# Gated-delta-rule decay: cumulative gate sums taken relative to the middle of each 128-token chunk, through an extra triangular constant matrix

A Trainium2 kernel in raw Bass, reviewed for correctness before it was run.

## The reference

~~~python
import jax, jax.numpy as jnp
from jax import lax
import numpy as np
D_MODEL = 1024
BATCH = 1
SEQ = 1024
DEPTH = 1
ATTN_HEAD_DIM = 64
ATTN_HEADS_PER_GROUP = 4
ATTN_GROUPS = ((128, 1), (512, 4), (2048, 16))
N_ATTN_GROUPS = 3
ATTN_HEADS = ATTN_HEADS_PER_GROUP * N_ATTN_GROUPS
ATTN_WIDTH = ATTN_HEADS * ATTN_HEAD_DIM
ATTN_OUT_WIDTH = ATTN_HEADS_PER_GROUP * ATTN_HEAD_DIM
ATTN_BLOCK = 128
DN_HEADS = 4
DN_HEAD_DIM = 128
DN_WIDTH = DN_HEADS * DN_HEAD_DIM
DN_CONV = 4
DN_CHUNK = 64
D_FF = 2816
FFN_CONV = 3
NORM_EPS = 1e-6
IN_SIZES = (ATTN_WIDTH, ATTN_WIDTH, ATTN_WIDTH,
            3 * DN_WIDTH,
            DN_HEADS, DN_HEADS,
            DN_WIDTH,
            D_MODEL, D_MODEL)
IN_WIDTH = sum(IN_SIZES)
kernel_name = "hybrid_dilated_attn_gated_deltanet_convglu"
def rms_norm(x, w):
    x32 = x.astype(jnp.float32)
    y = x32 * lax.rsqrt(jnp.mean(x32 * x32, axis=-1, keepdims=True) + NORM_EPS)
    return (y * w.astype(jnp.float32)).astype(x.dtype)
def l2_norm(x):
    return x * lax.rsqrt(jnp.sum(x * x, axis=-1, keepdims=True) + NORM_EPS)
def causal_dwconv(x, w):
    K = w.shape[0]
    S = x.shape[1]
    xp = jnp.pad(x, ((0, 0), (K - 1, 0), (0, 0)))
    return sum(xp[:, j:j + S] * w[j] for j in range(K))
def dilated_window_attention(q, k, v, window, dilation):
    B, S, H, Dh = q.shape
    span = window // dilation
    L = S // dilation
    nb = -(-L // ATTN_BLOCK)
    Lp = nb * ATTN_BLOCK
    Bp = B * dilation
    def to_blocks(t):
        t = t.astype(jnp.float32).reshape(B, L, dilation, H, Dh).transpose(0, 2, 1, 3, 4)
        t = t.reshape(Bp, L, H, Dh)
        t = jnp.pad(t, ((0, 0), (0, Lp - L), (0, 0), (0, 0)))
        return t.reshape(Bp, nb, ATTN_BLOCK, H, Dh)
    qb, kb, vb = to_blocks(q), to_blocks(k), to_blocks(v)
    def band_keys(t):
        prev = jnp.pad(t[:, :-1], ((0, 0), (1, 0), (0, 0), (0, 0), (0, 0)))
        return jnp.concatenate([prev, t], axis=2)
    kw, vw = band_keys(kb), band_keys(vb)
    s = jnp.einsum('bnqhd,bnkhd->bnhqk', qb, kw) * (Dh ** -0.5)
    blk = jnp.arange(nb)[:, None] * ATTN_BLOCK
    qpos = blk + jnp.arange(ATTN_BLOCK)[None, :]
    kpos = blk - ATTN_BLOCK + jnp.arange(2 * ATTN_BLOCK)[None, :]
    rel = qpos[:, :, None] - kpos[:, None, :]
    valid = (rel >= 0) & (rel <= span) & (kpos[:, None, :] >= 0)
    s = jnp.where(valid[None, :, None], s, -jnp.inf)
    m = jnp.max(s, axis=-1, keepdims=True)
    p = jnp.exp(s - m)
    den = jnp.sum(p, axis=-1)
    o = jnp.einsum('bnhqk,bnkhd->bnqhd', p, vw) / jnp.swapaxes(den, 2, 3)[..., None]
    lse = jnp.swapaxes(m[..., 0] + jnp.log(den), 2, 3)
    o = o.reshape(Bp, Lp, H, Dh)[:, :L].reshape(B, dilation, L, H, Dh)
    o = o.transpose(0, 2, 1, 3, 4).reshape(B, S, H, Dh)
    lse = lse.reshape(Bp, Lp, H)[:, :L].reshape(B, dilation, L, H)
    lse = lse.transpose(0, 2, 1, 3).reshape(B, S, H)
    return o, lse
def gated_delta_rule_chunked(q, k, v, g, beta):
    B, S, H, dk = q.shape
    dv = v.shape[-1]
    C = DN_CHUNK
    N = S // C
    def chunk(t):
        return t.reshape(B, N, C, H, -1).transpose(0, 3, 1, 2, 4)
    qc, kc, vc = chunk(q), chunk(k), chunk(v)
    gc = jnp.cumsum(g.reshape(B, N, C, H).transpose(0, 3, 1, 2), axis=-1)
    bc = beta.reshape(B, N, C, H).transpose(0, 3, 1, 2)[..., None]
    kb, vb = kc * bc, vc * bc
    incl = jnp.tril(jnp.ones((C, C), dtype=bool))
    strict = jnp.tril(jnp.ones((C, C), dtype=bool), -1)
    decay = jnp.exp(jnp.where(incl, gc[..., :, None] - gc[..., None, :], -jnp.inf))
    M = jnp.where(strict, jnp.einsum('bhncd,bhnjd->bhncj', kb, kc) * decay, 0.0)
    A = jnp.eye(C, dtype=jnp.float32) + M
    rhs = jnp.concatenate([vb, kb * jnp.exp(gc)[..., None]], axis=-1)
    uw = lax.linalg.triangular_solve(A, rhs, left_side=True, lower=True, unit_diagonal=True)
    u, w = uw[..., :dv], uw[..., dv:]
    qk = jnp.einsum('bhncd,bhnjd->bhncj', qc, kc) * decay
    q_dec = qc * jnp.exp(gc)[..., None]
    k_dec = kc * jnp.exp(gc[..., -1:] - gc)[..., None]
    g_last = jnp.exp(gc[..., -1])
    def step(state, inp):
        u_i, w_i, qk_i, qd_i, kd_i, gl_i = inp
        v_new = u_i - jnp.einsum('bhcd,bhde->bhce', w_i, state)
        o_i = (jnp.einsum('bhcd,bhde->bhce', qd_i, state)
               + jnp.einsum('bhcj,bhje->bhce', qk_i, v_new))
        state = state * gl_i[..., None, None] + jnp.einsum('bhcd,bhce->bhde', kd_i, v_new)
        return state, o_i
    xs = tuple(jnp.moveaxis(t, 2, 0) for t in (u, w, qk, q_dec, k_dec, g_last))
    state0 = jnp.zeros((B, H, dk, dv), dtype=jnp.float32)
    _, o = lax.scan(step, state0, xs)
    return o.transpose(1, 0, 3, 2, 4).reshape(B, S, H, dv)
def hybrid_mixer(xn, w_in, dn_conv_w, dn_a_log, dn_dt_bias, dn_onorm_w, w_pa, w_pb, w_o):
    B, S, _ = xn.shape
    proj = xn @ w_in
    split_at = [int(i) for i in np.cumsum(IN_SIZES)[:-1]]
    aq, ak, av, dqkv, dbeta, da, dz, gate_a, gate_b = jnp.split(proj, split_at, axis=-1)
    hs = (B, S, N_ATTN_GROUPS, ATTN_HEADS_PER_GROUP, ATTN_HEAD_DIM)
    aq, ak, av = aq.reshape(hs), ak.reshape(hs), av.reshape(hs)
    outs, lses = [], []
    for gi, (window, dilation) in enumerate(ATTN_GROUPS):
        o_g, lse_g = dilated_window_attention(aq[:, :, gi], ak[:, :, gi], av[:, :, gi], window, dilation)
        outs.append(o_g)
        lses.append(lse_g)
    alpha = jax.nn.softmax(jnp.stack(lses, axis=0), axis=0)
    o_a = jnp.sum(alpha[..., None] * jnp.stack(outs, axis=0), axis=0)
    o_a = o_a.reshape(B, S, ATTN_OUT_WIDTH).astype(xn.dtype)
    dqkv = jax.nn.silu(causal_dwconv(dqkv, dn_conv_w)).astype(jnp.float32)
    dq, dk, dv = jnp.split(dqkv, 3, axis=-1)
    hd = (B, S, DN_HEADS, DN_HEAD_DIM)
    dq = l2_norm(dq.reshape(hd)) * (DN_HEAD_DIM ** -0.5)
    dk = l2_norm(dk.reshape(hd))
    dv = dv.reshape(hd)
    beta = jax.nn.sigmoid(dbeta.astype(jnp.float32))
    g = -jnp.exp(dn_a_log.astype(jnp.float32)) * jax.nn.softplus(
        da.astype(jnp.float32) + dn_dt_bias.astype(jnp.float32))
    o_b = gated_delta_rule_chunked(dq, dk, dv, g, beta)
    o_b = rms_norm(o_b, dn_onorm_w) * jax.nn.silu(dz.astype(jnp.float32).reshape(hd))
    o_b = o_b.reshape(B, S, DN_WIDTH).astype(xn.dtype)
    y = jax.nn.sigmoid(gate_a) * (o_a @ w_pa) + jax.nn.sigmoid(gate_b) * (o_b @ w_pb)
    return y @ w_o
def conv_glu_ffn(xn, w_up, conv_w, conv_b, w_down):
    h = causal_dwconv(xn @ w_up, conv_w) + conv_b
    gate, val = jnp.split(h, 2, axis=-1)
    return (jax.nn.silu(gate) * val) @ w_down
def setup_inputs(seed: int = 0) -> dict:
    key = jax.random.key(seed)
    ks = jax.random.split(key, 20)
    f32 = jnp.float32
    def nrm(k, shape, scale):
        return jax.random.normal(k, shape, f32) * scale
    dt = jnp.exp(jax.random.uniform(ks[5], (DEPTH, DN_HEADS), f32)
                 * (jnp.log(0.1) - jnp.log(0.001)) + jnp.log(0.001))
    return {
        "x": nrm(ks[0], (BATCH, SEQ, D_MODEL), 1.0),
        "norm1_w": 1.0 + nrm(ks[1], (DEPTH, D_MODEL), 0.02),
        "w_in": nrm(ks[2], (DEPTH, D_MODEL, IN_WIDTH), D_MODEL ** -0.5),
        "dn_conv_w": nrm(ks[3], (DEPTH, DN_CONV, 3 * DN_WIDTH), DN_CONV ** -0.5),
        "dn_a_log": jnp.log(jax.random.uniform(ks[4], (DEPTH, DN_HEADS), f32, 1.0, 16.0)),
        "dn_dt_bias": dt + jnp.log(-jnp.expm1(-dt)),
        "dn_onorm_w": 1.0 + nrm(ks[6], (DEPTH, DN_HEAD_DIM), 0.02),
        "w_pa": nrm(ks[7], (DEPTH, ATTN_OUT_WIDTH, D_MODEL), ATTN_OUT_WIDTH ** -0.5),
        "w_pb": nrm(ks[8], (DEPTH, DN_WIDTH, D_MODEL), DN_WIDTH ** -0.5),
        "w_o": nrm(ks[9], (DEPTH, D_MODEL, D_MODEL), D_MODEL ** -0.5),
        "norm2_w": 1.0 + nrm(ks[10], (DEPTH, D_MODEL), 0.02),
        "w_up": nrm(ks[11], (DEPTH, D_MODEL, 2 * D_FF), D_MODEL ** -0.5),
        "ffn_conv_w": nrm(ks[12], (DEPTH, FFN_CONV, 2 * D_FF), FFN_CONV ** -0.5),
        "ffn_conv_b": nrm(ks[13], (DEPTH, 2 * D_FF), 0.01),
        "w_down": nrm(ks[14], (DEPTH, D_FF, D_MODEL), D_FF ** -0.5),
        "final_norm_w": 1.0 + nrm(ks[15], (D_MODEL,), 0.02),
    }
def reference(x, norm1_w, w_in, dn_conv_w, dn_a_log, dn_dt_bias, dn_onorm_w, w_pa, w_pb, w_o,
              norm2_w, w_up, ffn_conv_w, ffn_conv_b, w_down, final_norm_w):
    for l in range(DEPTH):
        h = x + hybrid_mixer(rms_norm(x, norm1_w[l]), w_in[l], dn_conv_w[l], dn_a_log[l],
                             dn_dt_bias[l], dn_onorm_w[l], w_pa[l], w_pb[l], w_o[l])
        x = h + conv_glu_ffn(rms_norm(h, norm2_w[l]), w_up[l], ffn_conv_w[l], ffn_conv_b[l], w_down[l])
    return rms_norm(x, final_norm_w)
_drawn_inputs = setup_inputs
def setup_inputs(seed=0):
    import zlib
    import numpy as np
    out = dict(_drawn_inputs(seed))
    spreads = {}
    factors = {'norm1_w': 4.433,
     'dn_onorm_w': 7.956,
     'norm2_w': 13.966,
     'ffn_conv_b': 27.247,
     'final_norm_w': 8.183}
    for name, (base, spread) in spreads.items():
        noise = np.random.default_rng([zlib.crc32(name.encode()), seed]).standard_normal(out[name].shape)
        drawn = base * np.exp(spread * noise) if base else spread * noise
        out[name] = __import__('jax').numpy.asarray(drawn.astype(out[name].dtype))
    for name, factor in factors.items():
        out[name] = (out[name] * factor).astype(out[name].dtype)
    return out
~~~

## The kernel before

This version passed the check below.

Parts that the change does not touch are left out, as marked.

~~~python
from contextlib import ExitStack
import concourse.bass as bass
from concourse import mybir
F32 = mybir.dt.float32
F32R = mybir.dt.float32r
ALU = mybir.AluOpType
ACT = mybir.ActivationFunctionType
AX = mybir.AxisListType.X
P = 128
S = 1024
D = 1024
NT = S // P
KT = D // P
HALF = 512
EPS = 1e-6
DH = 64
AH = 4
GROUPS = ((128, 1), (512, 4), (2048, 16))
NG = len(GROUPS)
AW = NG * AH * DH
AO = AH * DH
OC = DH + 2
ATT_SCALE = DH ** -0.5
NEG = -1.0e30
NH = 4
DK = 128
DW = NH * DK
CONV = 4
BASE = 16
NBLK = P // BASE
LEVELS = (4, 5, 6)
NBR = (AO + DW) // P
FF = 2816
FT = FF // P
FCONV = 3
COL_Q, COL_K, COL_V = 0, AW, 2 * AW
COL_DN = 3 * AW
COL_BA = COL_DN + 3 * DW
COL_Z = COL_BA + 2 * NH
COL_GATE = COL_Z + DW
OL_AT, OH_AT, PRAW_AT, LAST_ROW_AT = 158880, 183456, 208288, 224672
PT_FFN = 0
PT_BIAS = FCONV * 2 * FT
PT_DN = PT_BIAS + 2 * FT
PT_N2 = PT_DN + CONV * 3 * NH
PT_COLS = PT_N2 + KT
# ... lines 47 to 71 left out
OFF_PE = ("nv", "load", "ml", "sv0", "sv1", "sv2", "ts", "tl", "ex")
def att_units():
    return [(g, i) for g in range(NG) for i in range(NT)]
FIRST_DIRECT = NT - 1
def mixer_schedule(jobs):
# ... lines 77 to 82 left out
    GAP = {"a_qk": 3, "a_pT": 2, "a_pv": 1}
# ... lines 84 to 146 left out
def build(nc, x, norm1_w, w_in, dn_conv_w, dn_a_log, dn_dt_bias, dn_onorm_w, w_pa, w_pb, w_o,
# ... lines 148 to 151 left out
    conv_d = nc.dram_tensor("conv_d", [4 * NH, P, S], F32, kind="Internal").ap()
    og_d = nc.dram_tensor("og_d", [NG, S, AH * OC], F32, kind="Internal").ap()
    ob_d = nc.dram_tensor("ob_d", [NH, P, S], F32, kind="Internal").ap()
    gate_d = nc.dram_tensor("gate_d", [2 * KT, P, S], F32, kind="Internal").ap()
    h_d = nc.dram_tensor("h_d", [S, D], F32, kind="Internal").ap()
    glu_d = nc.dram_tensor("glu_d", [FT, P, S], F32, kind="Internal").ap()
    gsum_d = nc.dram_tensor("gsum_d", [FT, P, HALF], F32, kind="Internal").ap()
    rows_d = nc.dram_tensor("rows_d", [2, NT, NH * P], F32, kind="Internal").ap()
    m_d = nc.dram_tensor("m_d", [NT, NBLK, NH, BASE, BASE], F32, kind="Internal").ap()
    t_d = nc.dram_tensor("t_d", [NT, NBLK, NH, 2, BASE, BASE], F32, kind="Internal").ap()
    with ExitStack() as top:
        top.enter_context(nc.allow_non_contiguous_dma(reason="a few small parameter rows"))
        def sem(name):
            return top.enter_context(nc.semaphore(name))
        def psum(name, cols=HALF):
            return top.enter_context(nc.psum_tensor(name, [P, cols], F32))
        def sb(ctx, name, shape, dt=F32):
            return ctx.enter_context(nc.sbuf_tensor(name, shape, dt))
# ... lines 170 to 197 left out
class UpRoom:
    def __init__(self, nc, sem, xh, xh_at, xl, xl_at, ring, s_raw, base):
        KB = 1024
# ... lines 201 to 276 left out
    def high(self, nc, act, t, q):
# ... lines 278 to 280 left out
        else:
            self.wait_raw(act, t)
        nc.scalar.activation(self.vh[q], self.source(t, q), ACT.Copy).then_inc(self.s_vhi, 1)
    def low(self, nc, pool, t, q):
        pool.wait_ge(self.s_vhi, 7 * (t - 1) + q + 1)
# ... lines 286 to 289 left out
def load_branch_columns(eng, raw, m, w_pa2, w_pb2, loaded):
    cols = slice(m * P, (m + 1) * P)
    load_columns(eng, raw[:, 0:AO // P, :], w_pa2[:, cols], loaded)
    load_columns(eng, raw[:, AO // P:NBR, :], w_pb2[:, cols], loaded)
def norm_head(nc, sem, xd, norm1_w, norm2_w, dn_conv_w, ffn_conv_w, ffn_conv_b, ident, ones, prm, small,
              xs, xn, junk, n1w, stage, tps, prm_ps, acc, xh, xl, w_in2, ring, m_ring, s_x):
    ss, ms, rstd, mhalf = small[:, 0:8], small[:, 8:16], small[:, 16:24], small[:, 24:32]
# ... lines 297 to 329 left out
    def scalar(act):
# ... lines 331 to 336 left out
        def high(i):
            act.wait_ge(s_tr, i + 1)
            nc.scalar.activation(xh[:, :, i * P:(i + 1) * P], tps[i % 2].rearrange("p (k c) -> p k c", k=KT),
                                 ACT.Copy).then_inc(s_hi, 1)
        square(0)
        square(1)
        square(2)
        for i in range(NT):
            high(i)
            if i == 0:
                act.wait_ge(m_raw[0], 16)
                nc.scalar.activation(wh[:, 0, :, 0:2 * NH], raw[:, 0, :, 0:2 * NH], ACT.Copy).then_inc(m_whi, 1)
            if i + 3 < NT:
                square(i + 3)
            if i == 2:
                act.wait_ge(m_raw[1], 16)
                nc.scalar.activation(wh[:, 1], raw[:, 1], ACT.Copy).then_inc(m_whi, 1)
    def constants(pool):
        nc.gpsimd.memset(mhalf, -0.5).then_inc(s_id, 1)
        nc.gpsimd.memset(ones[:], 1.0).then_inc(s_id, 1)
        nc.gpsimd.memset(ident[:], 0.0).then_inc(s_id, 1)
        pool.wait_ge(s_id, 3)
# ... lines 359 to 448 left out
HALVES = ((0, HALF), (HALF, S))
def mixer(nc, sem, sb, acc, bank_ab, att_ps, ident, ones, prm, small, xh, xl, xd,
# ... lines 451 to 455 left out
    NJ = len(jobs)
# ... lines 457 to 505 left out
    with ExitStack() as ctx:
        rows_at = [nc.sbuf_base + j * D * 4 for j in range(3)]
        U = sb(ctx, "U", [P, P])
        Ls = sb(ctx, "Ls", [P, P])
        lmask = sb(ctx, "lmask", [P, len(LEVELS), P])
        bmask = sb(ctx, "bmask", [P, NBLK])
# ... lines 512 to 515 left out
        dtb = sb(ctx, "dtb", [P, NH])
        g_all = sb(ctx, "g_all", [P, NT, NH])
        beta = sb(ctx, "beta", [P, NT, NH])
        dec = sb(ctx, "dec", [P, 3, NT, NH])
# ... lines 520 to 532 left out
        O = sb(ctx, "O", [P, AH, OC])
# ... lines 534 to 542 left out
        oo = sb(ctx, "d_o_on", [P, 2, NH, P])
        o1, on = oo[:, 0], oo[:, 1]
        rows_at.append(nc.sbuf_base)
        PT = sb(ctx, "PT", [P, AH * 2, P])
        gates_at = nc.sbuf_base
        XB, vb, KQd, DTr, Pb, X1, Ub, St = (
            sb(ctx, "d_" + name, [P, NH, P]) for name in
            ("kb_kbT", "vb_R", "KQd", "DTr", "P", "T_vn", "U", "S"))
        y_at = nc.sbuf_base
        kd1, WT1 = sb(ctx, "d_kd1", [P, NH, P]), sb(ctx, "d_WT1", [P, NH, P])
        assert y_at == gates_at + 4 * S * 4 and nc.sbuf_base == y_at + S * 4
        ol_at = nc.sbuf_base
        WT0, kd0 = sb(ctx, "d_WT0", [P, NH, P]), sb(ctx, "d_kd0", [P, NH, P])
        ckqk = [sb(ctx, "ckqk0", [P, 2 * NH, P]), ckqk1]
        kd, WT = [kd0, kd1], [WT0, WT1]
        assert nc.sbuf_base == ol_at + 2 * S * 4
        V = [sb(ctx, f"V{j}", [P, NT, AH, DH + 1]) for j in range(2)]
        vt = sb(ctx, "vt", [P, S])
        sc = sb(ctx, "sc", [P, AH, 2 * P])
        with ExitStack() as early:
            cs = sb(early, "cs", [P, 2, S])
            so = sb(early, "so", [P, 2, S])
            sqb = sb(early, "sqb", [P, S])
            bas = sb(early, "bas", [P, S])
            bat = sb(early, "bat", [P, 6, NT, 2 * NH])
            fold = sb(early, "fold", [P, 2 * NH])
            rows_t = [sb(early, f"rows_t{j}", [P, P]) for j in range(2)]
        oh_at = ol_at + NBR * S * 4
        qk = [sb(ctx, "qk0", [P, 4, S])]
        praw_at = nc.sbuf_base
        assert praw_at >= oh_at + NBR * S * 4
        qk.append(sb(ctx, "qk1", [P, 4, S]))
        rows_at.append(nc.sbuf_base)
        stage_o = sb(ctx, "o_stage", [P, 2, NH, P])
        spread = stage_o[:].rearrange("p a h c -> p (a h c)").rearrange("p (a h c) -> p a h c", a=2, h=NH)
        oh = nc.alloc_sbuf_tensor_at("g_oh", [P, NBR, S], F32R, offset=oh_at)
        ol = nc.alloc_sbuf_tensor_at("g_ol", [P, NBR, S], F32R, offset=ol_at)
        gates = nc.alloc_sbuf_tensor_at("g_gates", [P, 2, 2, S], F32, offset=gates_at)
        cb = [qk[1][:, j, 0:NG * AH * OC].rearrange("p (g h c) -> p g h c", g=NG, h=AH) for j in range(2)]
        gate = [qk[1][:, 2 + j, :] for j in range(2)]
        ocb = PT[:, 0:2, :].rearrange("p a c -> p (a c)")
        def a_part(t, c):
            return t[:, DW // P:NBR, c * P:(c + 1) * P]
        def b_part(t, c):
            return t[:, 0:DW // P, c * P:(c + 1) * P]
        def bc(ap):
            return ap.unsqueeze(2).to_broadcast([P, NH, P])
        def bh(ap):
            return ap.unsqueeze(1).to_broadcast([P, NH, P])
        xs = [qk[i // 4][:, i % 4, :] for i in range(NT)]
        xn = [sc[:].rearrange("p a c -> p (a c)"), PT[:].rearrange("p a c -> p (a c)")]
        n1w = oo[:].rearrange("p a h c -> p (a h c)")
        stage = V[0][:].rearrange("p i h c -> p (i h c)")[0:2 * FT, 0:9 * P].rearrange("p (j c) -> p j c", c=P)
        (h_sync, h_scalar, h_consts, h_powers, h_vector, h_tensor), s_prm, s_ident = norm_head(
            nc, sem, xd, norm1_w, norm2_w, dn_conv_w, ffn_conv_w, ffn_conv_b, ident, ones, prm, small,
            xs, xn, vt[:], n1w, stage, [att_ps[:, :], bank_ab[:, :]], acc[1][:, HALF:HALF + PT_COLS], acc,
            xh, xl, w_in2, ring, m_ring, s_rows)
        A4 = bank_a[:, :].rearrange("p (h c) -> p h c", h=NH)
        B4 = bank_b[:, :].rearrange("p (h c) -> p h c", h=NH)
        att0 = att_ps[:, 0:HALF]
        att4 = att_ps[:, :].rearrange("p (h c) -> p h c", h=AH)
        def dilated(ap, g):
# ... lines 605 to 737 left out
                    sp.wait_ge(s_obst, 16 * (c + 1))
                    if c >= 2:
                        sp.wait_ge(s_obl, ob_no[("osplit", c - 2)])
                    sp.dma_start(stage_o[:, c % 2], ob_d[:, :, c * P:(c + 1) * P].rearrange("h p c -> p h c")
                                 ).then_inc(s_ostage[c % 2], 16)
                if kind == "gload":
                    m = it[1]
                    sp.wait_ge(s_a, a_taken[("so", NT - 1)])
                    sp.wait_ge(s_gst[m], 16 * (KT // 2 + 1))
                    sp.dma_start(gates[:, m], gate_d.rearrange("(j m) p c -> m p j c", j=2)[m]
                                 ).then_inc(s_gate[m], 16)
        def x_gpsimd(pool):
            g = nc.gpsimd
            steps = 0
            h_consts(pool)
            def step(ins):
                nonlocal steps
                steps += 1
                ins.then_inc(s_const, 1)
                pool.wait_ge(s_const, steps)
            step(g.memset(U[:], 1.0))
            step(g.memset(Ls[:], 1.0))
            step(g.memset(hp64[:], -0.5))
            step(g.affine_select(out=U[:], in_=U[:], compare_op=ALU.is_ge, fill=0.0, base=0, pattern=[[1, P]],
                                 channel_multiplier=-1))
            step(g.affine_select(out=Ls[:], in_=Ls[:], compare_op=ALU.is_gt, fill=0.0, base=0, pattern=[[-1, P]],
                                 channel_multiplier=1))
            g.memset(tiny[:], 0.0).then_inc(s_tri, 1)
            h_powers(pool)
            step(g.memset(lmask[:], 0.0))
            for n, lv in enumerate(LEVELS):
                size = 1 << lv
                nb = P // (2 * size)
                v = lmask[:, n, :].rearrange("p (b t s) -> p b t s", t=2, s=size)[:, :, 0, :]
                step(g.memset(v, 1.0))
                step(g.affine_select(out=v, in_=v, compare_op=ALU.is_ge, fill=0.0, base=-size,
                                     pattern=[[-2 * size, nb], [0, size]], channel_multiplier=1))
                step(g.affine_select(out=v, in_=v, compare_op=ALU.is_gt, fill=0.0, base=2 * size,
                                     pattern=[[2 * size, nb], [0, size]], channel_multiplier=-1))
            step(g.memset(bmask[:], 1.0))
            step(g.affine_select(out=bmask[:], in_=bmask[:], compare_op=ALU.is_ge, fill=0.0, base=0,
                                 pattern=[[-BASE, NBLK]], channel_multiplier=1))
            step(g.affine_select(out=bmask[:], in_=bmask[:], compare_op=ALU.is_gt, fill=0.0, base=BASE,
                                 pattern=[[BASE, NBLK]], channel_multiplier=-1))
            step(g.memset(sol[:], 0.0))
            step(g.affine_select(out=sol[:, 0], in_=sol[:, 0], compare_op=ALU.not_equal, fill=1.0, base=0,
                                 pattern=[[1, BASE], [-1, BASE]], channel_multiplier=0))
            step(g.memset(amask[:], 0.0))
            step(g.affine_select(out=amask[:], in_=amask[:], compare_op=ALU.is_ge, fill=NEG, base=0,
                                 pattern=[[1, 2 * P]], channel_multiplier=-1))
            step(g.affine_select(out=amask[:], in_=amask[:], compare_op=ALU.is_ge, fill=NEG, base=P,
                                 pattern=[[-1, 2 * P]], channel_multiplier=1))
            step(g.memset(dmask[:], 0.0))
            step(g.affine_select(out=dmask[:], in_=dmask[:], compare_op=ALU.is_ge, fill=NEG, base=0,
                                 pattern=[[-1, P]], channel_multiplier=1))
            step(g.affine_select(out=dmask[:, 0:64], in_=dmask[:, 0:64], compare_op=ALU.is_ge, fill=NEG, base=63,
                                 pattern=[[0, 64]], channel_multiplier=-1))
            step(g.memset(St[:], 0.0))
            pool.wait_ge(s_prm, 1)
            for j in range(2):
                step(g.memset(V[j][:, :, :, DH:DH + 1], 1.0))
            g.memset(O[:, :, DH + 1], 0.0).then_inc(s_masks, 1)
            def out_norm(c):
# ... lines 801 to 871 left out
        def x_scalar(act):
            g = nc.scalar
            h_scalar(act)
            for it in items:
                kind = it[0]
                if kind == "w":
# ... lines 878 to 880 left out
                    if 2 <= n < NJ:
                        act.wait_ge(s_raw[n % 2], 16 * (n // 2 + 1))
                        g.activation(wh[:, n % 2], raw[:, n % 2], ACT.Copy).then_inc(s_whi, 1)
                    if n >= NJ:
                        act.wait_ge(g_raw[n % 2], 32)
                        g.activation(wh[:, n % 2, 0:NBR], raw[:, n % 2, 0:NBR], ACT.Copy).then_inc(g_whi, 1)
                if kind == "evac":
                    n = it[1]
# ... lines 889 to 893 left out
                    if jk == "ba":
                        g.activation(bas[0:4 * NH, :], a[0:4 * NH, :], ACT.Copy).then_inc(s_taken, 1)
                    if jk == "conv":
                        if t == 0:
                            act.wait_ge(s_prm, 1)
                        w = PT_DN + (CONV - 1) * 3 * NH + t
                        g.activation(cs[:, conv_no[n] % 2, :], a[:], ACT.Copy,
                                     scale=prm[:, w:w + 1]).then_inc(s_tap0, 1)
                    if jk == "z":
                        m = conv_no[n]
                        act.wait_ge(s_cst[m % 2], 16 * ((m - 1) // 2))
                        g.activation(so[:, m % 2, :], a[:], ACT.Silu).then_inc(s_taken, 1)
                    if jk in ("q", "k"):
# ... lines 907 to 914 left out
                        g.activation(residues(qk[grp % 2][:, (0 if jk == "q" else 2) + t % 2, :], grp),
                                     dilated(a[:], grp), ACT.Copy).then_inc(s_taken, 1)
                    if jk == "v":
                        if t:
                            act.wait_ge(s_atpe, att_no[("vT", t - 1)])
                        g.activation(residues(vt[:], t // 2), dilated(a[:], t // 2), ACT.Copy).then_inc(s_taken, 1)
                    if jk == "gate":
                        if t == 0:
                            act.wait_ge(s_atpe, att_no[("a_qk", (1, NT - 1))])
                        if t >= 2:
                            act.wait_ge(s_gst[t % 2], 16 * (t // 2))
                        g.activation(gate[t % 2], a[:], ACT.Sigmoid).then_inc(s_taken, 1)
                if kind == "silu":
                    n, m = it[1], conv_no[it[1]]
                    act.wait_ge(s_taken, n + 1)
                    if m > 2:
                        act.wait_ge(s_cst[m % 2], 16 * ((m - 1) // 2))
                        act.wait_ge(s_sqr, min(m - 2, 2 * NH))
                    g.activation(so[:, m % 2, :], cs[:, m % 2, :], ACT.Silu).then_inc(s_silu, 1)
                if kind == "gates":
                    act.wait_ge(s_small, 48)
                    act.wait_ge(s_link, 2)
                    g.activation(beta[:], bat[:, 0, :, 0:NH], ACT.Sigmoid).then_inc(s_bact, 1)
                    g.activation(bat[:, 3, :, 0:NH], bat[:, 1, :, 0:NH], ACT.Abs).then_inc(s_bact, 1)
                    act.wait_ge(s_bact, 2)
                    g.activation(bat[:, 4, :, 0:NH], bat[:, 3, :, 0:NH], ACT.Exp, scale=-1.0).then_inc(s_bact, 1)
                    g.activation(bat[:, 3, 0, NH:2 * NH], alog[:], ACT.Exp).then_inc(s_bact, 1)
                    act.wait_ge(s_link, 4)
                    g.activation(bat[:, 5, :, 0:NH], bat[:, 4, :, 0:NH], ACT.Ln).then_inc(s_bact, 1)
                if kind == "gatesum":
                    act.wait_ge(s_atpe, att_no[it])
                    g.activation(g_all[:].rearrange("p c h -> p (c h)"), att0[:, 0:NT * NH], ACT.Copy, scale=-1.0)
                    g.activation(rows_t[0][0:NT * NH, :], att0[0:NT * NH, P:2 * P], ACT.Copy, scale=-1.0)
                    g.activation(dec[:].rearrange("p a c h -> p (a c h)"), att0[:, 0:3 * NT * NH],
                                 ACT.Exp).then_inc(s_attk, 1)
                if kind == "rowsT":
                    act.wait_ge(s_atpe, att_no[it])
                    g.activation(rows_t[1][0:NT * NH, :], att0[0:NT * NH, 0:P], ACT.Copy).then_inc(s_attk, 1)
                if kind == "dn":
                    name, c = it[1:]
                    if name == "kkD":
                        act.wait_ge(s_gu, 2 * c + 1)
                        for h in range(NH):
                            ins = g.activation(DTr[:, h, :], DTr[:, h, :], ACT.Exp, bias=g_all[:, c, h:h + 1])
                        ins.then_inc(s_gu, 1)
                    if name == "vn":
                        act.wait_ge(s_dn, dn_done[(name, c)])
                        g.activation(X1[:], A4, ACT.Copy).then_inc(s_a, 1)
                if kind == "a_qk":
                    grp, i = it[1]
                    nk = P * len(key_tiles(grp, i))
                    act.wait_ge(s_nm, unit_no[it[1]])
                    for q in range(AH):
                        last = g.activation(sc[:, q, 0:nk], sc[:, q, 0:nk], ACT.Exp, bias=mx[:, 1, q:q + 1],
                                            scale=ATT_SCALE)
                    last.then_inc(s_p, 1)
                if kind == "a_pT":
                    nb = AH * len(key_tiles(*it[1]))
                    act.wait_ge(s_atpe, att_no[it])
                    g.activation(PT[:, 0:nb, :].rearrange("p b c -> p (b c)"), att_ps[:, 0:nb * P],
                                 ACT.Copy).then_inc(s_attk, 1)
                if kind == "cmbA":
                    i = it[1]
                    cbs = cbs2[i % 2]
                    act.wait_ge(s_cd, i + 1)
                    g.activation(cbs[:, 1], cbs[:, 0], ACT.Exp, scale=ATT_SCALE).then_inc(s_ce, 1)
                if kind == "cmbT":
                    i = it[1]
                    act.wait_ge(s_atpe, att_no[it])
                    g.activation(a_part(oh, i), att0[:, 0:2 * P].rearrange("p (a c) -> p a c", a=2),
                                 ACT.Copy).then_inc(s_oah, 1)
                if it in ob_no:
                    c = it[-1]
# ... lines 988 to 993 left out
                    source = stage_o[:, c % 2] if kind == "osplit" else ckz[:]
                    g.activation(b_part(oh, c), source, ACT.Copy).then_inc(s_obh, 1)
        def x_vector(dve):
            g = nc.vector
# ... lines 998 to 1005 left out
            def variance(c):
# ... lines 1007 to 1009 left out
                dve.wait_ge(s_ov, 2 * c + 1)
                g.tensor_scalar(tiny[:, 1, :], tiny[:, 1, :], EPS, None, ALU.add).then_inc(s_ov, 1)
            m_, t_ = m16[0:NBLK * NH], sol[0:NBLK * NH, 0]
            half = BASE // 2
            diag = half * BASE + half
            def strided(ap, start, *dims):
                return bass.AP(tensor=ap.tensor, offset=ap.offset + start, ap=[list(ap.ap[0]), *map(list, dims)])
            def solve(part, c):
                if part == 0:
                    dve.wait_ge(s_ml, 16 * (c + 1))
                    if c:
                        dve.wait_ge(s_ts, 16 * c)
                    link(g.tensor_copy(strided(t_, BASE, [diag, 2], [1, 1]), strided(m_, 1, [diag, 2], [1, 1])))
                    for i in range(2, half):
                        pr = strided(prod[0:NBLK * NH], 0, [i * i, 2], [i, i], [1, i])
                        link(g.tensor_tensor(pr, strided(m_, i, [diag, 2], [0, i], [BASE, i]),
                                             strided(t_, 0, [diag, 2], [1, i], [BASE, i]), ALU.mult))
                        link(g.reduce_sum(strided(t_, i * BASE, [diag, 2], [1, i]), pr, AX))
                    return
# ... lines 1029 to 1034 left out
                else:
                    link(g.tensor_tensor(pr, strided(t_, diag, [BASE, half], [0, half], [1, half]),
                                         strided(t_, half * BASE, [0, half], [1, half], [BASE, half]), ALU.mult))
                    link(g.reduce_sum(low, pr, AX))
                    g.tensor_copy(sol[0:NBLK * NH, 1].rearrange("p j i -> p i j"), t_).then_inc(s_sol, 1)
            g.tensor_tensor(fold[:], ident[:, 0:2 * NH], ident[:, 2 * NH:4 * NH], ALU.add).then_inc(s_fold, 1)
            for it in items:
# ... lines 1042 to 1145 left out
                if kind == "a_qk":
# ... lines 1147 to 1154 left out
                    link(g.reduce_max(mx[:, 0, :], sc[:, :, 0:nk], AX))
                    g.tensor_scalar(mx[:, 1, :], mx[:, 0, :], -ATT_SCALE, None, ALU.mult).then_inc(s_nm, 1)
                if kind == "a_pv":
                    u = unit_no[it[1]]
# ... lines 1159 to 1161 left out
                    g.tensor_copy(O[:, :, 0:DH + 1],
                                  att0[:, 0:AH * (DH + 1)].rearrange("p (h c) -> p h c", h=AH)).then_inc(s_attk, 1)
                    g.tensor_copy(O[:, :, DH + 1].rearrange("p (i a) -> p a i", a=2),
                                  mx[:, 0, :].rearrange("p (a i) -> p a i", a=2)).then_inc(s_o, 1)
# ... lines 1166 to 1193 left out
                if kind == "cmbT":
                    i = it[1]
                    dve.wait_ge(s_oah, i + 1)
                    g.tensor_tensor(a_part(ol, i), att0[:, 0:2 * P].rearrange("p (a c) -> p a c", a=2),
                                    a_part(oh, i).bitcast(F32), ALU.subtract).then_inc(s_attk, 1)
        def x_tensor(pe):
            t_ = nc.tensor
            h_tensor(pe)
            def each_head(out4, lhs, rhs, transpose=False):
                for h in range(NH):
                    r = ident[:] if rhs is None else rhs[:, h, :]
                    if transpose:
                        last = t_.transpose(out4[:, h, :], lhs[:, h, :], ident[:])
                    else:
                        last = t_.matmul(out4[:, h, :], lhs[:, h, :], r, start=True, stop=True)
                return last
            for it in items:
# ... lines 1211 to 1218 left out
                    if jobs[n][0] == "ba":
                        mm = product2(nc, acc[n % 2][0:4 * NH, :], wh[:, n % 2, k, 0:4 * NH], xh[:, k, :], xl[:, k, :],
                                      halves, k == 0, k == KT - 1)
                    else:
                        mm = product3(nc, acc[n % 2], wh[:, n % 2, k, :], wl[:, n % 2, k, :], xh[:, k, :],
                                      xl[:, k, :], halves, k == 0, k == KT - 1)
                    if k == KT - 1:
                        mm.then_inc(s_acc, 1)
                if kind == "ssq":
                    t = it[1]
                    pe.wait_ge(s_sqr, t + 1)
                    for c in range(NT):
                        last = t_.matmul(bank_b[:, t * NT + c:t * NT + c + 1], sqb[:, c * P:(c + 1) * P],
                                         ones[:, 0:1], start=True, stop=True)
                    last.then_inc(s_ssq, 1)
                if it in att_no:
                    if att_no[it] > 1:
                        pe.wait_ge(s_attk, att_no[it] - 1)
                if kind == "gates":
                    pe.wait_ge(s_fold, 1)
                    pe.wait_ge(s_taken, 1)
                    for c in range(NT):
                        last = t_.matmul(att0[:, c * 2 * NH:(c + 1) * 2 * NH], bas[0:4 * NH, c * P:(c + 1) * P],
                                         fold[0:4 * NH, :], start=True, stop=True)
                    last.then_inc(s_atpe, 1)
                if kind == "gatesum":
                    pe.wait_ge(s_tri, 1)
                    for j, m in enumerate((U, Ls, ones)):
                        last = t_.matmul(att0[:, j * NT * NH:(j + 1) * NT * NH], m[:],
                                         g_all[:].rearrange("p c h -> p (c h)"), start=True, stop=True)
                    last = t_.matmul(att0[0:NT * NH, P:2 * P], g_all[:].rearrange("p c h -> p (c h)"), U[:],
                                     start=True, stop=True)
                    last.then_inc(s_atpe, 1)
                if kind == "rowsT":
                    pe.wait_ge(s_scale, 1)
                    t_.matmul(att0[0:NT * NH, 0:P], nbr[:].rearrange("p c h -> p (c h)"), ident[:], start=True,
                              stop=True).then_inc(s_atpe, 1)
                if kind == "vT":
                    pe.wait_ge(s_taken, job_no[("v", it[1])] + 1)
                    for i in range(NT):
                        last = t_.transpose(att_ps[:, i * P:(i + 1) * P], vt[:, i * P:(i + 1) * P], ident[:])
                    last.then_inc(s_atpe, 1)
                if kind == "a_qk":
                    grp, i = it[1]
                    tiles = key_tiles(grp, i)
                    keys = slice(tiles[0] * P, (tiles[-1] + 1) * P)
                    for h in (0, 2, 1, 3):
                        rows = slice((h % 2) * DH, (h % 2 + 1) * DH)
                        last = t_.matmul(att4[:, slot(h), 0:P * len(tiles)],
                                         qk[grp % 2][rows, h // 2, i * P:(i + 1) * P],
                                         qk[grp % 2][rows, 2 + h // 2, keys], start=True, stop=True)
                    last.then_inc(s_atpe, 1)
                if kind == "a_pT":
                    grp, i = it[1]
                    nb = len(key_tiles(grp, i))
                    pe.wait_ge(s_p, unit_no[it[1]])
                    for q in range(AH):
                        for b in range(nb):
                            j = q * nb + b
                            last = t_.transpose(att_ps[:, j * P:(j + 1) * P], sc[:, q, b * P:(b + 1) * P], ident[:])
                    last.then_inc(s_atpe, 1)
                if kind == "a_pv":
                    grp, i = it[1]
                    tiles = key_tiles(grp, i)
                    for h in range(AH):
                        for b, tile in enumerate(tiles):
                            last = t_.matmul(att0[:, h * (DH + 1):(h + 1) * (DH + 1)],
                                             PT[:, slot(h) * len(tiles) + b, :], V[grp % 2][:, tile, h, :],
                                             start=b == 0, stop=b == len(tiles) - 1)
                    last.then_inc(s_atpe, 1)
                if kind == "cmbT":
                    pe.wait_ge(s_co, it[1] + 1)
                    for j in range(2):
                        last = t_.transpose(att0[:, j * P:(j + 1) * P], ocb[:, j * P:(j + 1) * P], ident[:])
                    last.then_inc(s_atpe, 1)
                if kind == "dn" and it[1] not in OFF_PE:
# ... lines 1295 to 1301 left out
                    if name == "kt":
# ... lines 1303 to 1305 left out
                        pe.wait_ge(s_ckqk[c % 2], 16 * (c // 2 + 1))
                        last = each_head(A4, kc, None, True)
                    if name == "kkD":
                        pe.wait_ge(s_a, a_taken[("kt", c)])
                        last = each_head(A4, kc, XB)
                    if name == "vq":
                        pe.wait_ge(s_ckv, 16 * (c + 1))
                        each_head(A4, kc, qc)
                        last = each_head(B4, ckv, None, True)
                    if name[0] == "P":
                        pe.wait_ge(s_ex, 2 * c + 2)
# ... lines 1317 to 1346 left out
def merge_and_project(nc, sem, acc, every, ident, small, prm, xh, xl, w_pa2, w_pb2, w_o2, places, ready,
                      gate_d, xd, h_d, w_up2, ring, g_ring, u_ring, ups):
    ss, ms, rstd, mhalf = small[:, 0:8], small[:, 8:16], small[:, 16:24], small[:, 24:32]
    NA, NB = AO // P, DW // P
    NW = NBR
    PAIR = 2
# ... lines 1353 to 1357 left out
    NJ = len(mixer_jobs())
# ... lines 1359 to 1417 left out
    def m_scalar(act):
        def split(m):
            act.wait_ge(s_raw[slot(m)], 32 * (m // 2 + 1))
            act.wait_ge(s_pb, m - 1)
            nc.scalar.activation(wh[:, slot(m), 0:NW], raw[:, slot(m), 0:NW], ACT.Copy).then_inc(s_whi, 1)
        def split_w(half, k):
            act.wait_ge(s_praw[k // PAIR], 16 * (half + 1))
            nc.scalar.activation(ph[k], praw[:, k, :], ACT.Copy).then_inc(s_phi, 1)
        for m in range(KT):
            if 0 < m < KT - 1:
# ... lines 1428 to 1432 left out
            act.wait_ge(s_y2, m + 1)
            nc.scalar.activation(xh[:, m, :], yt[:], ACT.Copy).then_inc(s_yh, 1)
        act.wait_ge(s_pb, KT)
        for k in range(2 * NA, KT):
# ... lines 1437 to 1443 left out
        for j in range(2):
            act.wait_ge(u_raw[0], 32)
            nc.scalar.activation(wh[:, j], raw[:, j], ACT.Copy).then_inc(u_whi, 1)
        for st in range(NT + 1):
            if st < NT:
# ... lines 1449 to 1453 left out
            if st:
                act.wait_ge(s_f, 2 * st)
                nc.scalar.activation(xh[:, :, (st - 1) * P:st * P], xf[st - 1], ACT.Copy).then_inc(s_hi, 1)
        def whole(n, full):
            act.wait_ge(ups.s_full, full)
            nc.scalar.activation(ups.th[n][:], ups.tf[n][:], ACT.Copy).then_inc(ups.s_high, 1)
        act.wait_ge(s_mm, NT)
        ups.high(nc, act, 1, 0)
# ... lines 1462 to 1501 left out
    def m_vector(dve):
# ... lines 1503 to 1529 left out
        for st in range(NT):
# ... lines 1531 to 1538 left out
            if st >= 2:
                dve.wait_ge(s_tr, st - 1)
            nc.vector.tensor_scalar(xn[st % 2], h[st][:, :], rstd[:, st:st + 1], None, ALU.mult).then_inc(s_xn, 1)
        weigh(NT - 1)
        half = KT // 2
# ... lines 1544 to 1644 left out
def ffn(nc, sem, sb, mixed, merged, merged_banks, acc, bank_ab, att_ps, every, prm, small, xh, xl, w_up2, w_dn2, h_d, glu_d, gsum_d, final_norm_w,
# ... lines 1646 to 1652 left out
    NHALF = D // HALF
    LAST = FT - 1
    NP = 7
    KH = FT // 2
    NTH = NT // 2
    TAIL = 3
    RING = 4
    NS = NP * KH
# ... lines 1661 to 1676 left out
    HQ = ("00", "01", "10", "11")
# ... lines 1678 to 1680 left out
    KB = 1024
# ... lines 1682 to 1699 left out
    def result(i, name):
        if name == "u":
            return running[:, i, :]
        return h[NTH * int(name[0]) + i][:, int(name[1]), :]
    def early(st):
        return 0 if st < NTH else 1
    early_end = [add_no[4, st, "00"] if st < NTH else add_no[3, st - NTH, "11"] for st in range(NT)]
# ... lines 1707 to 1729 left out
    with nc.Block() as block:
# ... lines 1731 to 1808 left out
        def _(act):
            x_scalar(act)
            m_scalar(act)
            def tap0(t, j):
# ... lines 1813 to 1820 left out
                nc.scalar.activation(cv[:, j, :], banks(t)[j][:], ACT.Identity, bias=prm[:, b:b + 1],
                                     scale=prm[:, w:w + 1]).then_inc(s_tap0, 1)
            def silu(t):
                act.wait_ge(s_taken, 2 * t + 1)
                nc.scalar.activation(cv[:, 0, :], cv[:, 0, :], ACT.Silu).then_inc(s_silu, 1)
            def first_copy(t):
                act.wait_ge(s_prod, NP * (t - 1) + 1)
                nc.scalar.activation(ups.one, banks(t)[0][:, 0:HALF], ACT.Copy).then_inc(s_one, 1)
            def split(n):
                p, kk = steps[n]
# ... lines 1831 to 1835 left out
                for what, to, src in (("w", w_high[:, n % RING, :], w_raw(n)), ("glu", g_high[:, n % RING, :], glu_raw(n))):
                    if (what, p, kk) in sum_no and not (what == "w" and p == 0):
                        act.wait_ge(s_comb, sum_no[what, p, kk])
                    nc.scalar.activation(to, src, ACT.Copy).then_inc(s_high, 1)
            def square(late, st):
                act.wait_ge(s_sum, (late_end if late else early_end)[st])
# ... lines 1842 to 1846 left out
            def keep(i):
                act.wait_ge(s_sum, add_no[0, i, "00"])
                if i == 0:
                    act.wait_ge(s_prod, NP * LAST)
                nc.scalar.activation(running[:, i, :], row_banks(0)[i], ACT.Copy).then_inc(s_one, 1)
            def scale_first(st):
                act.wait_ge(s_rstd, st + 1)
                act.wait_ge(s_first, square_no[0, st])
                e = early(st)
                nc.scalar.activation(h[st][:, e, :], h[st][:, e, :], ACT.Copy,
                                     scale=rstd[:, st:st + 1]).then_inc(s_y, 1)
            tap0(0, 0)
            for t in range(1, FT):
# ... lines 1860 to 2155 left out
_OUTS = [((1, S, D), "float32")]
_INS = ["x", "norm1_w", "w_in", "dn_conv_w", "dn_a_log", "dn_dt_bias", "dn_onorm_w", "w_pa", "w_pb", "w_o",
        "norm2_w", "w_up", "ffn_conv_w", "ffn_conv_b", "w_down", "final_norm_w"]
def kernel(**inputs):
# ... lines 2160 to 2165 left out
    for name in _INS:
        a = _np.ascontiguousarray(inputs[name])
        arrays[f"in_{name}_dram"] = a
        args.append(nc.dram_tensor(f"in_{name}_dram", a.shape, _mybir.dt.from_np(a.dtype), kind="ExternalInput").ap())
    for i, (shape, dtype) in enumerate(_OUTS):
        dt = _mybir.dt.from_np(_np.dtype(dtype))
        args.append(nc.dram_tensor(f"out_{i}_dram", shape, dt, kind="ExternalOutput").ap())
# ... lines 2173 to 2176 left out
~~~

## The change

The decay inside a chunk depends only on differences of cumulative log gates. The row and column terms fed to the exponential can therefore both be measured from the chunk's middle, which keeps their magnitudes smaller and loses fewer bits. A second constant, `Um`, is `U` with one subtracted on its first 64 rows. It is built by the Pool engine beside `U` and `Ls` and used for `g_all` and `rows_t[0]`. The absolute sums still go through `U`, `Ls` and `ones` into `dec`.

~~~diff
--- before.py
+++ after.py
@@ -566,8 +566,9 @@
             bas = sb(early, "bas", [P, S])
             bat = sb(early, "bat", [P, 6, NT, 2 * NH])
             fold = sb(early, "fold", [P, 2 * NH])
             rows_t = [sb(early, f"rows_t{j}", [P, P]) for j in range(2)]
+            Um = sb(early, "Um", [P, P])
         oh_at = ol_at + NBR * S * 4
         qk = [sb(ctx, "qk0", [P, 4, S])]
         praw_at = nc.sbuf_base
         assert praw_at >= oh_at + NBR * S * 4
@@ -761,8 +762,10 @@
             step(g.affine_select(out=U[:], in_=U[:], compare_op=ALU.is_ge, fill=0.0, base=0, pattern=[[1, P]],
                                  channel_multiplier=-1))
             step(g.affine_select(out=Ls[:], in_=Ls[:], compare_op=ALU.is_gt, fill=0.0, base=0, pattern=[[-1, P]],
                                  channel_multiplier=1))
+            step(g.tensor_copy(Um[:], U[:]))
+            step(g.tensor_scalar(Um[0:P // 2, :], U[0:P // 2, :], -1.0, None, ALU.add))
             g.memset(tiny[:], 0.0).then_inc(s_tri, 1)
             h_powers(pool)
             step(g.memset(lmask[:], 0.0))
             for n, lv in enumerate(LEVELS):
@@ -942,9 +945,9 @@
                     act.wait_ge(s_link, 4)
                     g.activation(bat[:, 5, :, 0:NH], bat[:, 4, :, 0:NH], ACT.Ln).then_inc(s_bact, 1)
                 if kind == "gatesum":
                     act.wait_ge(s_atpe, att_no[it])
-                    g.activation(g_all[:].rearrange("p c h -> p (c h)"), att0[:, 0:NT * NH], ACT.Copy, scale=-1.0)
+                    g.activation(g_all[:].rearrange("p c h -> p (c h)"), att0[:, 3 * NT * NH:4 * NT * NH], ACT.Copy, scale=-1.0)
                     g.activation(rows_t[0][0:NT * NH, :], att0[0:NT * NH, P:2 * P], ACT.Copy, scale=-1.0)
                     g.activation(dec[:].rearrange("p a c h -> p (a c h)"), att0[:, 0:3 * NT * NH],
                                  ACT.Exp).then_inc(s_attk, 1)
                 if kind == "rowsT":
@@ -1242,12 +1245,12 @@
                                          fold[0:4 * NH, :], start=True, stop=True)
                     last.then_inc(s_atpe, 1)
                 if kind == "gatesum":
                     pe.wait_ge(s_tri, 1)
-                    for j, m in enumerate((U, Ls, ones)):
+                    for j, m in enumerate((U, Ls, ones, Um)):
                         last = t_.matmul(att0[:, j * NT * NH:(j + 1) * NT * NH], m[:],
                                          g_all[:].rearrange("p c h -> p (c h)"), start=True, stop=True)
-                    last = t_.matmul(att0[0:NT * NH, P:2 * P], g_all[:].rearrange("p c h -> p (c h)"), U[:],
+                    last = t_.matmul(att0[0:NT * NH, P:2 * P], g_all[:].rearrange("p c h -> p (c h)"), Um[:],
                                      start=True, stop=True)
                     last.then_inc(s_atpe, 1)
                 if kind == "rowsT":
                     pe.wait_ge(s_scale, 1)
~~~

## The check

The check is the build for the chip, then a run in the instruction-level simulator with its race detector on. The run must end, and the outputs must be finite and agree with the reference within bounds. The ways it can end:

A. it passes
B. a data race: two accesses to the same memory (SBUF, PSUM or DRAM) that nothing orders, a PSUM bank conflict among them
C. a semaphore race: a wait that different increments can meet, or an increment or clear that is not ordered with a wait and can change what the wait sees
D. deadlock or hang: instructions wait on each other for ever, whether the build finds the cycle, the simulator stops, or the run times out
E. NaN or inf turns up in an output or on the way
F. wrong values: finite, but they differ from the reference by more than the check allows
G. a read of memory that was never written or still holds another tile's data, or an access out of bounds
H. the build refuses the kernel: no space, an operand or instruction that the hardware rules do not allow, or a check of the builder such as low-precision accumulation
I. the chip stops the program with an error

## The review, before the run

**Algebra.** `U[p, i]` is 1 for i >= p. Subtracting 1 on rows 0..63 makes `Um^T g` equal to G_i - G_63. Both `g_all` and `rows_t[0]` now come from `Um`, so their difference does not change. The visible consumer is `ACT.Exp, bias=g_all[:, c, h:h + 1]` over `DTr`. `dec` still reads columns 0..95, from `U`, `Ls` and `ones`. A mask on `DTr` in the omitted lines should survive a common shift.

**PSUM.** NT*NH is 32. The four column products take columns 0..127 of `att0`, and `g_all` reads 96..127. The row product takes columns 128..255 on partitions 0..31. Nothing overlaps, all lie in one 2 KiB bank, and every group is a single matmul with `start=True`, as before. One `s_atpe` and one `s_attk` increment remain.

**Pool to PE ordering.** Both new instructions go through `step`, which waits for its own increment. `g.memset(tiny[:], 0.0).then_inc(s_tri, 1)` follows them, and PE executes `pe.wait_ge(s_tri, 1)` before reading `Um`. The partial rewrite of rows 0..63 comes after the copy has completed. `steps` counts itself, so two more steps do not disturb that wait.

**Space.** The `early` block grows to 27,680 bytes per partition. `qk0`, `qk1` and `stage_o` take more from the same base, so the allocation fits.

**Lifetime of `Um`, the least trusted place.** `Um` is allocated in `early`, whose stack closes before `qk` is allocated. The `early` tensors therefore share bytes with `qk0` and `qk1`. Offsets from the start of `qk0`:

- `cs` 0..8191, `so` ..16383, `sqb` ..20479, `bas` ..24575
- `bat` 24576..26111, `fold` ..26143, `rows_t` ..27167
- `Um` 27168..27679

`qk1` starts at 16384, so its slice 2 covers 24576..28671. `Um` lies inside `qk[1][:, 2, :]`, at about columns 648..775.

That slice is in use at the start of the kernel: `xs = [qk[i // 4][:, i % 4, :] for i in range(NT)]` makes it `xs[6]`, the landing place of input row tile 6 in `norm_head`. Each of the eight tiles has its own slot, so the loads have no slot reuse to wait for.

The older `early` tensors hold results of the projections or later work, and `fold` is written on the vector queue. They belong to the time after the norm has finished with `xs`. `Um` does not. Pool writes it right after `U` and `Ls`, between `h_consts(pool)` and `h_powers(pool)`. The only waits visible there are on `s_id` and on Pool's own `s_const`.

`h_powers` appears to supply the reciprocal norms that tile 6 needs before it can be normalised. The `Um` writes therefore come before the last read of `xs[6]`. There are two cases:

- If the row DMA lands first, Pool overwrites 128 columns of x in all 128 token rows of tile 6.
- If Pool writes first, the DMA replaces `Um` with x, and `gatesum` multiplies by input data.

Neither order is right, and no visible semaphore orders the DMA write against the Pool writes. The Trainium skill's page "DMA: Bandwidth & Descriptors" says that the full completion increment is what shows that a transfer's data has landed, and Pool waits on no such count here. The race detector should report the pair before the comparison of outputs. Allocating `Um` in `ctx`, or building it after the norm, would avoid the overlap.

**Later overlap.** Group 1's q/k evacuation rewrites `qk1` after `gatesum`. `bat` and `rows_t` already needed that order, so it is likely safe.

Chances: A 3%, B 86%, C 1%, D 1%, E 1%, F 6%, G 1%, H 1%, I 0%.

Forecast: B.

## The result

The version failed with a data race.

~~~text
RaceCondition: Single-core race (core 0)
WRITE(qk1) without proper synchronization with prior op WRITE(Um) which is Pool instruction #15, but this WRITE is only synchronized with Pool instructions through #4. The current op is SDMA packets on HWDGE queue of SP (qSPDynamicHW) engines 0,1,2,3,4,5,6,7,8,9,10,11,12,13,14,15 (#9 on engine 0).
Prior Instruction I-3242 :  PL TensorCopy wait:S[m_const_step]>=5 out=[dt.float32@Um_set:[[128, 128], [1, 128]]] in=[dt.float32@U_set:[[128, 128], [1, 128]]]  update:S[m_const_step]++1
Current Instruction I-121 :  SP DMACopy out=[dt.float32@qk1_set+2048:[[4096, 128], [1, 1024]]] in=[dt.float32@in_x_dram_set+786432:[[1024, 128], [1, 1024]]] queue=qSPDynamicHW mode=Copy oob_is_err=True cce_op=AluOpType.bypass single_packet=False ant_dge_precooked=True  update:S[rows_loaded6]+=16
~~~

## The repair

A later version passed the same check. Against the failing version:

~~~diff
--- before.py
+++ after.py
@@ -561,26 +561,26 @@
         sc = sb(ctx, "sc", [P, AH, 2 * P])
         with ExitStack() as early:
             cs = sb(early, "cs", [P, 2, S])
             so = sb(early, "so", [P, 2, S])
             sqb = sb(early, "sqb", [P, S])
             bas = sb(early, "bas", [P, S])
             bat = sb(early, "bat", [P, 6, NT, 2 * NH])
             fold = sb(early, "fold", [P, 2 * NH])
             rows_t = [sb(early, f"rows_t{j}", [P, P]) for j in range(2)]
-            Um = sb(early, "Um", [P, P])
         oh_at = ol_at + NBR * S * 4
         qk = [sb(ctx, "qk0", [P, 4, S])]
         praw_at = nc.sbuf_base
         assert praw_at >= oh_at + NBR * S * 4
         qk.append(sb(ctx, "qk1", [P, 4, S]))
         rows_at.append(nc.sbuf_base)
         stage_o = sb(ctx, "o_stage", [P, 2, NH, P])
+        Um = nc.alloc_sbuf_tensor_at("Um", [P, P], F32, offset=rows_at[-1])
         spread = stage_o[:].rearrange("p a h c -> p (a h c)").rearrange("p (a h c) -> p a h c", a=2, h=NH)
         oh = nc.alloc_sbuf_tensor_at("g_oh", [P, NBR, S], F32R, offset=oh_at)
         ol = nc.alloc_sbuf_tensor_at("g_ol", [P, NBR, S], F32R, offset=ol_at)
         gates = nc.alloc_sbuf_tensor_at("g_gates", [P, 2, 2, S], F32, offset=gates_at)
         cb = [qk[1][:, j, 0:NG * AH * OC].rearrange("p (g h c) -> p g h c", g=NG, h=AH) for j in range(2)]
         gate = [qk[1][:, 2 + j, :] for j in range(2)]
         ocb = PT[:, 0:2, :].rearrange("p a c -> p (a c)")
         def a_part(t, c):
             return t[:, DW // P:NBR, c * P:(c + 1) * P]
~~~

## Which parts matter

Each of these was run through the same check:

- only the part of the repair at lines 578 to 578 (from `spread = stage_o[:].rearrange("p a h c -> p (a h c)").rearrange("p (a `) of the failing version: passed the check

## Why

**The fault.** The cause is the place where `Um` was allocated: `Um = sb(early, "Um", [P, P])`. The `early` stack closes before `qk0` and `qk1` are allocated, so its tensors share bytes with them. Counted from the start of `qk0`, the `early` tensors before `Um` take:

- `cs` 8192, `so` 8192, `sqb` 4096 and `bas` 4096 bytes, reaching 24576;
- `bat` 1536, `fold` 32 and `rows_t` 1024 bytes, reaching 27168.

`Um` then occupies 27168 to 27679. `qk0` is 16384 bytes, so `qk[1][:, 2, :]` covers 24576 to 28671. `Um` lies inside it, at about columns 648 to 775, if the allocator adds no padding.

That slice has an early use. `xs = [qk[i // 4][:, i % 4, :] for i in range(NT)]` makes it `xs[6]`, where input rows 768 to 895 land.

**How the message arises.** The reported DMA writes `qk1_set+2048`, which is slice 2 because 2 × 1024 = 2048. It reads `in_x_dram_set+786432`, and 786432 / 1024 is row 768, so this is tile 6. Its semaphore is `rows_loaded6`.

The prior operation is the Pool `TensorCopy` from `U` to `Um`, waiting for `S[m_const_step]>=5`. Five `step` calls precede it: two memsets of `U` and `Ls`, the memset of `hp64`, and two `affine_select` calls. It is therefore `step(g.tensor_copy(Um[:], U[:]))`.

The waits that `step` adds order Pool only against itself. `s_tri` orders the new writes before PE's reads. Neither orders Pool against the row load. The tool says the DMA is synchronized with Pool only through instruction #4, while the copy is #15.

**The repair.** The line that matters is `Um = nc.alloc_sbuf_tensor_at("Um", [P, P], F32, offset=rows_at[-1])`. `rows_at[-1]` is the base recorded just before `stage_o` is allocated, so `Um` now shares the first 512 bytes per partition of `stage_o` and is clear of `qk1`. Adding only this line passed. It rebinds the name `Um`, so the Pool and PE code use the new place, and the `early` tensor is never written.

Deleting the `early` line is therefore tidying and is not needed for the pass.

This is a cure and does not merely silence the detector: the two writes no longer touch the same bytes. No wait was added. `Um` still borrows memory, but from a tensor whose visible first use comes late. The printed `stage_o` load waits on `s_obst`, for outputs of the delta-rule chunks, and those chunks use the gate sums that `gatesum` produces.

**What stays open.** Uses of `spread`, of `rows_at` and of the norm's body are in omitted lines, so the absence of a conflict there rests on the passing run. The evidence does not identify Pool instruction #4. It also does not show what values the failing version would have produced. Allocating `Um` in `ctx` with bytes of its own was not run.

## On a chip

The fault would very probably do harm on a chip: if the row DMA lands after Pool's writes, `gatesum` multiplies by input data, and if Pool writes after the DMA has landed but before tile 6 has been read, part of that tile is replaced by the triangular matrix. This rests on the printed code, which shows no wait between these Pool writes and that load, on the tool message, by which the load is ordered only after Pool's instructions through #4, and on the Trainium skill's page "DMA: Bandwidth & Descriptors", by which only a DMA's full completion count shows that its data has landed. The reads in the norm are partly omitted, so it is not shown which damage would appear.

## The review in hindsight

The review was right in letter and cause. The deciding step was to convert the allocations to byte offsets and then ask what else uses those bytes at that time: "`Um` lies inside `qk[1][:, 2, :]`, at about columns 648..775", followed by the reading of `xs` that makes the slice "the landing place of input row tile 6". The tool named that tile and that DMA.

It also noticed why the older `early` tensors were no precedent: they belong to later work, while `Um` is written between `h_consts(pool)` and `h_powers(pool)`. Checking that `s_tri` covers PE's reads did not lead it to treat the new writes as fully ordered.

One remark was looser than the rest. It offered "Allocating `Um` in `ctx`" as a way out without counting the space. If `LAST_ROW_AT` is the address of `stage_o`, which `PRAW_AT` plus 16384 suggests, `stage_o` ends at 228768 and only 608 of the 229376 bytes remain. The omitted allocations, and any bytes kept back for DMA descriptors, decide whether 512 more would fit; this was not run. The repair that passed reused the bytes of `stage_o`.

## What to carry to other kernels

When a tensor is added to a scope whose bytes are handed out again, compute its byte range and list every other tensor and view on that range, including views used before the scope's usual work begins. Neighbours in the scope prove nothing if the new tensor is written earlier than they are. A semaphore from the new writer to its own reader does not order that writer against a DMA into the aliased tensor. Moving the tensor to bytes where the check found no conflicting use removed the race here without any new wait.
